# A change to a kernel

A Trainium2 kernel in raw Bass. Each change is traced through the code before it is run; then its result is given, and at the end why.

## The inputs

From the reference program:

~~~python
D_MODEL = 2048
BATCH = 1
SEQ = 256
DEPTH = 1
GRID_W = 64
D_ATTN = D_MODEL // 2
HEAD_DIM = 128
N_ATTN_HEADS = D_ATTN // HEAD_DIM
WIN_R = 8
WIN_C = 16
D_REC = D_MODEL - D_ATTN
REC_BLOCKS = 8
REC_BLOCK_W = D_REC // REC_BLOCKS
CONV_W = 4
C_RG = 8.0
D_IN_PROJ = 3 * D_ATTN + 2 * D_REC
D_FF = -(-8 * D_MODEL // (3 * 256)) * 256
D_PLE = 256
EPS = 1e-6
NEG_INF = -1e9
GLA_HEADS = 4
GLA_DK = 64
GLA_DV = 128
GLA_GATE_RANK = 16
GLA_TAU = 16.0
GLA_CHUNK = 64
DIL_HEADS = 12
DIL_PATTERNS = ((128, 1), (512, 4), (2048, 16))
ROPE_THETA = 500000.0
ROPE_DIM = HEAD_DIM // 4
MASK_VALUE = -1e30
PEER_HEADS = 8
PEER_NKEYS = 128
PEER_NEXPERTS = PEER_NKEYS * PEER_NKEYS
PEER_QDIM = 256
PEER_TOPK = 16
PEER_TOKEN_BLOCK = 128
GLA_QK_W = GLA_HEADS * GLA_DK
GLA_V_W = GLA_HEADS * GLA_DV
DIL_W = DIL_HEADS * HEAD_DIM
MIX_W = GLA_V_W + DIL_W
IN_SPLITS = (GLA_QK_W, GLA_QK_W, GLA_V_W, GLA_GATE_RANK, GLA_GATE_RANK, GLA_V_W, DIL_W, DIL_W, DIL_W)
IN_W = sum(IN_SPLITS)
def setup_inputs(seed=0):
    out = dict(first_inputs(seed))
    for name, value in second_inputs(seed + 1).items():
        if name != "x":
            out[name + "_2"] = value
    return out
def setup_inputs(seed=0):
    import zlib
    import numpy as np
    out = dict(_drawn_inputs(seed))
    spreads = {}
    factors = {'rpb': 4.123,
     'b_rg_a': 8.0,
     'b_rg_i': 8.0,
     'g_attn_out': 3.862,
     'g_rec_out': 3.746,
     'g_mix_post': 2.938,
     'g_ffn_pre': 3.043,
     'g_ffn_post': 3.99,
     'g_ple_pre': 7.586,
     'g_ple_post': 4.067,
     'norm1_g_2': 5.567,
     'gla_up_f_2': 3.262,
     'gla_bias_f_2': 6.991,
     'gla_up_b_2': 3.577,
     'gla_bias_b_2': 7.076,
     'gla_out_g_2': 25.692,
     'q_norm_g_2': 8.0,
     'k_norm_g_2': 8.0,
     'norm2_g_2': 33.68}
    for name, (base, spread) in spreads.items():
        noise = np.random.default_rng([zlib.crc32(name.encode()), seed]).standard_normal(out[name].shape)
        drawn = base * np.exp(spread * noise) if base else spread * noise
        out[name] = jnp.asarray(drawn.astype(out[name].dtype))
    for name, factor in factors.items():
        out[name] = (out[name] * factor).astype(out[name].dtype)
    return out
~~~

## The kernel

This version passes the check below. Parts that the changes do not touch are left out, as marked.

~~~python
import numpy as np
import concourse.bass as bass
from concourse import mybir
from contextlib import ExitStack
F32 = mybir.dt.float32
F32R = mybir.dt.float32r
U32 = mybir.dt.uint32
ALU = mybir.AluOpType
ACT = mybir.ActivationFunctionType
AX = mybir.AxisListType
P = 128
T = 256
TT = T // P
D = 2048
KB = D // P
DFF = 5632
FB = DFF // P
EPS = 1e-6
NCH = 512
HD = 128
SCALE = HD ** -0.5
HEADS1 = 8
HEADS2 = 12
# ... lines 24 to 35 left out
def after(name, pieces):
    return 4 * ROUND0[name] + pieces
# ... lines 38 to 50 left out
def shape_constants():
# ... lines 52 to 68 left out
    col = np.arange(64)
# ... lines 70 to 74 left out
    times = (gap <= 64).astype(np.float32) + (gap % 4 == 0) + (gap % 16 == 0)
    times = times.reshape(TT, P, T).transpose(1, 0, 2).astype(np.float32)
    dil = np.stack([np.where(times == 0, -1e30, 0.0), times], 1).astype(np.float32)
    return c, band, dil
def build(nc, stream, cols, cons, band, dil, x, rpb, w_gates, gains, p_t, w_proj, w_gd, up_fb,
          qk_gain, sub_keys, spill, out):
    ctx = ExitStack()
    with ctx:
# ... lines 83 to 90 left out
        X_AT = 8032
# ... lines 92 to 102 left out
        W_AT = RING_AT + 40960
        assert base + W_AT + 131072 <= nc.sbuf_usable_end, (base, nc.sbuf_usable_end)
        xh = place("xh", [P, KB, T], X_AT, F32R)
# ... lines 106 to 111 left out
        Z_AT = W_AT + 40960
# ... lines 113 to 115 left out
        def col(name, i, n=1):
            o, _ = COLS[name]
            return cols_sb[:, o + i:o + i + n]
        ident, ones, iota = con("ident"), con("ones"), con("iota")
        def st(i, n=1):
            return small[:, i:i + n]
        ps = ctx.enter_context(nc.psum_tensor("ps", [P, 8, 512], F32))
        loaded = [sem(f"loaded{k}") for k in range(4)]
        hi_done, unit_used, half_used = sem("hi_done"), sem("unit_used"), sem("half_used")
        lo_done = [sem(f"lo_done{k}") for k in range(4)]
        free_d, free_a = sem("free_d"), sem("free_a")
        x_hi, x_lo = sem("x_hi"), sem("x_lo")
        dch, ach = sem("dve_chain"), sem("act_chain")
        got_const, got_x, got_wg, got_bias, got_gain = (sem(n) for n in (
# ... lines 130 to 134 left out
        conv_done, gates_done, tanh_done, decay_done, z_done, sqrt_done, gelu_done = (
# ... lines 136 to 138 left out
        at_s, at_b, at_m, at_e, at_p, at_t, at_c, at_o, at_f = (sem(n) for n in (
            "scores_done", "bias_added", "max_done", "exp_done", "probs_ready", "probs_turned",
            "probs_copied", "heads_done", "heads_copied"))
        mo_sq, mo_sum, mo_ms, mo_rt, mo_ready = (sem(n) for n in (
# ... lines 143 to 165 left out
        xc = place("xc", [P, 8, T], Z_AT + 8320)
        q_t = place("q_t", [P, 8, T], Z_AT + 8320 + 8192)
        k_t = place("k_t", [P, 8, T], Z_AT + 8320 + 2 * 8192)
        v_n = place("v_n", [P, TT, 1024], Z_AT + 8320 + 3 * 8192)
        yg = place("yg", [P, 8, T], Z_AT + 8320 + 4 * 8192)
        th_a = place("th_a", [P, 2, 8, T], Z_AT + 8320 + 5 * 8192)
        th_i = place("th_i", [P, 2, 8, T], Z_AT + 8320 + 7 * 8192)
        band_sb = place("band_sb", [P, 64], Z_AT + 8320 + 9 * 8192)
        mo_r = place("mo_r", [P, 2, T], Z_AT + 8320 + 9 * 8192 + 256)
        wg = place("wg", [P, 32, P], W_AT + 16384)
        bias = place("bias", [P, HEADS1, TT, T], W_AT + 16384)
        t_z1 = place("t_z1", [P, 8, T], W_AT + 32768)
        attn_t = place("attn_t", [P, 8, T], W_AT + 32768)
        A1 = Z_AT + 8320 + 5 * 8192
        at1 = [place(f"at1_{i}", [P, 2, TT, T], A1 + 4096 * i) for i in range(3)]
# ... lines 181 to 193 left out
        NM, SM, SI = 16, 24, 32
        LAMW = 40
        CSP = 104
# ... lines 197 to 203 left out
        qn, kn, vn = (place(n, [P, TT, HEADS2 * HD], Z_AT + 12288 * k)
                      for k, n in enumerate(("qn", "kn", "vn")))
        qk_n = (qn, kn)
        GZ = Z_AT + 36864
# ... lines 208 to 224 left out
        q_t2 = place("q_t2", [P, HEADS2, T], W_AT + 16384)
        k_t2 = place("k_t2", [P, HEADS2, T], W_AT + 28672)
        dil_sb = place("dil_sb", [P, 2, TT, T], GZ + 12288)
        at2 = [place(f"at2_{i}", [P, 2, TT, T], GZ + 16384 + 4096 * i) for i in range(3)]
# ... lines 229 to 250 left out
        class Chain:
# ... lines 252 to 261 left out
            def wait(self):
                self.eng.wait_ge(self.s, self.value())
            def link(self, ins):
                self.inc(ins)
                self.wait()
            def enter(self, reg, per):
                self.reg, self.per, self.k = reg, per, 0
            def leave(self, times):
# ... lines 270 to 275 stand in the diff
            nth = 1 if (d, c) in ((0, 2), (1, 1)) else 0
            return ps[:, 4 + c % 2 + 2 * nth, half * T:(half + 1) * T]
        def out_part(b):
            return b // 2 % 2, 2 * (b // 4) + b % 2
        def tr_slot(s):
            return ps[:, 4 + s % 4, (s // 4) * T:(s // 4) * T + T]
# ... lines 282 to 313 left out
        def _(act):
# ... lines 315 to 319 left out
            def take_hi(i, k, first=False):
                act.wait_ge(loaded[k], i * 16 + 16)
                if not first:
                    act.wait_ge(unit_used, i * 4 + (k - 3))
                nc.scalar.activation(hi[:, k, :], raw[:, k, :], ACT.Copy).then_inc(hi_done, 1)
            def norm(n, gain, partial=False):
# ... lines 326 to 335 left out
                for kb in range(KB):
                    act.wait_ge(tr_done, 16 * n + kb + 1)
                    nc.scalar.activation(xh[:, kb, :], tr_slot(kb % 8), ACT.Copy,
                                         scale=col(gain, kb)).then_inc(x_hi, 1)
# ... lines 340 to 342 left out
            nc.scalar.activation(st(LAMW, 16), st(LAMW, 16), ACT.Exp, scale=-1.0).then_inc(soft_e, 1)
# ... lines 344 to 349 left out
            def tanh_group(g, n):
                z, which = g // 2, g % 2
                if n == 0:
                    act.wait_ge(gates_done, g + 1)
# ... lines 354 to 356 left out
                nc.scalar.activation(to, ps[:, 4 + n // 2, (n % 2) * T:(n % 2) * T + T], ACT.Tanh,
                                     scale=0.5, bias=st(BA2 + 16 * which + 8 * z + n))\
                    .then_inc(tanh_done, 1)
            def decay(z, n):
                c, t = 8 * z + n, (t_z0, t_z1)[z]
                if n == 0:
                    act.wait_ge(tanh_done, 16 * z + 8)
                    act.wait_ge(conv_done, 8)
                nc.scalar.activation(t[:, n, :], th_a[:, z, n, :], ACT.Tanh, scale=st(CSP + c),
                                     bias=st(CSP + c)).then_inc(ach, 1)
                chain.n += 1
                chain.wait()
                nc.scalar.activation(th_a[:, z, n, :], th_a[:, z, n, :], ACT.Exp,
                                     scale=st(CSP + 16 + c), bias=st(CSP + 16 + c))\
                    .then_inc(decay_done, 1)
            def root(z):
                t = (t_z0, t_z1)[z]
# ... lines 374 to 401 stand in the diff
                    n = n0 + h
                    act.wait_ge(at_m, n + 1)
                    for qt in range(TT):
                        if times is None:
                            ins = nc.scalar.activation(
                                p_sb_[:, h % 2, qt, :], s_sb[:, h % 2, qt, :], ACT.Exp,
                                bias=st(NM + 2 * (h % 4) + qt),
                                accum_out=st(SM + 2 * (h % 4) + qt))
                        else:
                            ins = nc.scalar.activation(
                                p_sb_[:, h % 2, qt, :], s_sb[:, h % 2, qt, :], ACT.Exp,
                                bias=st(NM + 2 * (h % 4) + qt))
                    ins.then_inc(at_e, 1)
                def copy_turned(h):
                    n = n0 + h
                    act.wait_ge(at_t, n + 1)
                    if h >= 2:
                        act.wait_ge(at_o, n - 1)
                    nc.scalar.activation(pt[:, h % 2, :, :],
                                         ps[:, 6, :].rearrange("p (a b) -> p a b", a=2),
                                         ACT.Copy).then_inc(at_c, 1)
                    if times is not None:
# ... lines 424 to 444 stand in the diff
                per = 22 if name == "down" else 8
                a0 = {"out1": 8, "down": 56}[name]
                def squares(where):
                    pair = where % 2
                    act.wait_ge(unit_used, after(name, per * (where + 1)))
                    if where >= 2:
                        act.wait_ge(free_a, a0 + where - 1)
# ... lines 452 to 455 left out
                    ins.then_inc(free_a, 1)
# ... lines 457 to 473 left out
            def silu(f, s):
                act.wait_ge(unit_used, f * 4 + after("ffn", 2))
                act.wait_ge(prod_done, f - 1) if not isinstance(f, int) or f >= 2 else None
                nc.scalar.activation(sil[:, s, :], t_bank(2 * s), ACT.Silu).then_inc(free_a, 1)
# ... lines 478 to 532 left out
            def log_sigmoid_parts():
                act.wait_ge(g_pe, 2)
                for m in range(4):
                    ins = nc.scalar.activation(g1[:, m, :], tr_slot(4 + m), ACT.Abs,
                                               bias=col("gla_b", m))
# ... lines 538 to 543 left out
            def decays():
# ... lines 545 to 550 left out
                nc.scalar.activation(g4[:], g4[:], ACT.Exp, scale=1.0 / 16).then_inc(g_act, 1)
            def silu_r():
                act.wait_ge(unit_used, after("in2", 24))
                for tt in range(TT):
                    ins = nc.scalar.activation(sra[:, tt, :], ps[:, 2 + tt, :], ACT.Silu)
                ins.then_inc(free_a, 1)
            def qk_squares(c):
                act.wait_ge(unit_used, after("in2", 32 + 8 * c))
# ... lines 559 to 565 left out
                ins.then_inc(free_a, 1)
# ... lines 567 to 576 left out
            def q_copy(h):
                act.wait_ge(qk_turned, h + 1)
                nc.scalar.activation(q_t2[:, h, :], tr_slot(h % 8), ACT.Copy).then_inc(q_copied, 1)
            act.wait_ge(got_in2, 48)
            nc.scalar.activation(wgd_h[:], wgd[:], ACT.Copy).then_inc(g_act, 1)
            tasks = {11: [(log_sigmoid_parts,)], 15: [(decays,)], 27: [(silu_r,)],
                     61: [(qk_root, 0)], 69: [(o_squares,)], 72: [(o_root,)], 83: [(qk_root, 1)]}
            for c in range(6):
                tasks[35 + 8 * c] = [(qk_squares, c)]
            for h in range(HEADS2):
                tasks[75].append((q_copy, h))
            for u in range(96):
                take_hi(ROUND0["in2"] + u // 4, u % 4)
                for f, *a in tasks.get(u, []):
                    f(*a)
            act.wait_ge(g_pe, 7)
            act.dma_start(dil_sb[:], dil).then_inc(got_dil, 16)
            for kb in range(4):
# ... lines 595 to 601 stand in the diff
                    take_hi(i + ROUND0["out2"], k)
            norm(4, "g_n2")
            act.dma_start(spill, hx[:]).then_inc(spilled, 16)
            with act.Fori(0, 8) as i:
                for k in range(4):
                    take_hi(i + ROUND0["query"], k)
            act.wait_ge(spilled, 16)
            def expert_gelu(j, bank):
                act.wait_ge(unit_used, j * 2 + after("peer_down", 2))
                to = gm[:, j, :] if isinstance(j, int) else \
                    gm[:, bass.ds(j, 1), :].rearrange("p a t -> p (a t)")
                nc.scalar.activation(to, t_bank(bank), ACT.Gelu_apprx_tanh).then_inc(free_a, 1)
# ... lines 614 to 635 left out
            act.wait_ge(unit_used, after("peer_up", 0))
            act.dma_start(hx_end[:], spill).then_inc(got_h, 16)
            def up_round(i, first=False, half=0):
                for k in range(4):
                    if not first:
                        act.wait_ge(unit_used, i * 4 + after("peer_up", k - 3))
# ... lines 642 to 644 left out
                    nc.scalar.activation(hg_h[:, k, :], h, ACT.Copy).then_inc(hh_done, 1)
# ... lines 646 to 656 left out
        def _(dve):
# ... lines 658 to 660 left out
            def norm(n, gain):
# ... lines 662 to 669 left out
                for kb in range(KB):
                    dve.wait_ge(x_hi, 16 * BUILD[n] + kb + 1)
                    V.scalar_tensor_tensor(out=xl[:, kb, :], in0=tr_slot(kb % 8),
                                           scalar=col(gain, kb), in1=xh[:, kb, :].bitcast(F32),
                                           op0=ALU.mult, op1=ALU.subtract).then_inc(x_lo, 1)
# ... lines 675 to 694 left out
            V.tensor_scalar(st(BA2, 32), col("b_a", 0, 32), 0.5, None, ALU.mult).then_inc(dch, 1)
            chain.n += 3
            chain.wait()
            V.memset(st(LAMW), 0.0).then_inc(soft_c, 1)
            norm(0, "g_mix")
            def block_copy(b, to, scale=None):
                dve.wait_ge(unit_used, after("in1", 2 * b + 2))
                if scale is None:
                    ins = V.tensor_copy(to, t_bank(b % 4))
                else:
                    ins = V.tensor_scalar(to, t_bank(b % 4), scale, None, ALU.mult)
                ins.then_inc(free_d, 1)
                return ins
            for n in range(8):
                block_copy(n, xr[:, n, 2:258])
                dve.wait_ge(free_d, n + 1)
                link(V.tensor_scalar(xc[:, n, :], xr[:, n, 0:T], col("conv_w", n),
                                     col("conv_b", n), ALU.mult, ALU.add))
                for j in range(1, 4):
                    ins = V.scalar_tensor_tensor(out=xc[:, n, :], in0=xr[:, n, j:j + T],
                                                 scalar=col("conv_w", 8 * j + n),
                                                 in1=xc[:, n, :], op0=ALU.mult, op1=ALU.add)
                    if j < 3:
# ... lines 718 to 751 stand in the diff
                                            op0=ALU.mult, op1=ALU.mult))
                for n in range(8):
                    if z == 0:
                        a, b, o = th_a[:, z, n, :], t[:, n, :], th_i[:, z, n, :]
# ... lines 756 to 766 stand in the diff
                chain.inc(V.tensor_tensor(
# ... lines 768 to 774 stand in the diff
                    dve.wait_ge(at_s, n + 1)
                    if h >= 2:
                        dve.wait_ge(at_e, n - 1)
                    V.tensor_tensor(s_sb[:, h % 2], ps[:, 4 + h % 2, :].rearrange(
                        "p (a b) -> p a b", a=2), bias_of(h), ALU.add).then_inc(at_b, 1)
                    dve.wait_ge(at_b, n + 1)
                    V.tensor_reduce(st(NM + 2 * (h % 4), 2), s_sb[:, h % 2], AX.X, ALU.max,
                                    negate=True).then_inc(at_m, 1)
                def second(h):
                    n = n0 + h
                    dve.wait_ge(at_e, n + 1)
                    sm, si = SM + 2 * (h % 4), SI + 2 * (h % 4)
                    if times is not None:
                        for qt in range(TT):
                            chain.inc(V.scalar_tensor_tensor(
                                out=p_sb_[:, h % 2, qt], in0=p_sb_[:, h % 2, qt], scalar=1.0,
                                in1=times[:, qt], op0=ALU.mult, op1=ALU.mult,
                                accum_out=st(sm + qt)))
                        chain.wait()
                    link(V.reciprocal(st(si, 2), st(sm, 2)))
                    for qt in range(TT):
                        ins = V.tensor_scalar(p_sb_[:, h % 2, qt], p_sb_[:, h % 2, qt],
                                              st(si + qt), None, ALU.mult)
# ... lines 798 to 832 stand in the diff
                                       op1=ALU.subtract).then_inc(x_lo, 1)
            def post_chunks(name, n):
                dve.wait_ge(got_gain, 16 * (n + 1))
                for c in range(4):
                    dve.wait_ge(free_a, {"out1": 8, "down": 56}[name] + c + 1)
                    for tt in range(TT):
# ... lines 839 to 843 left out
                    ins.then_inc(free_d, 1)
                chain.wait()
            def post(n, frees):
                dve.wait_ge(free_d, frees)
# ... lines 848 to 858 left out
            dve.wait_ge(free_a, 12)
            post(0, 30)
            norm(1, "g_ffn")
            def hidden(f, s, first=False):
                dve.wait_ge(unit_used, f * 4 + after("ffn", 4))
                dve.wait_ge(free_a, f + 13)
# ... lines 865 to 871 left out
                V.tensor_tensor(hid_l[:, bass.ds(f, 1), :].rearrange("p a t -> p (a t)")
# ... lines 873 to 875 left out
                                ALU.subtract).then_inc(free_d, 1)
                dve.wait_ge(free_d, f + 31)
# ... lines 878 to 924 left out
                chain.inc(V.tensor_tensor_scan(o, con("scan"), a, 0.0, ALU.mult, ALU.add))
# ... lines 926 to 1012 left out
            def states(d):
                dve.wait_ge(g_pe, 5 + d)
                for n in range(3):
                    c = n if d == 0 else 3 - n
                    for half in range(2):
                        at, m = inc_at(d, c, half), 2 * d + half
                        for hd in range(2):
                            rows = slice(64 * hd, 64 * hd + 64)
                            add = at[rows, hd * P:(hd + 1) * P]
# ... lines 1022 to 1031 left out
                    if n < 2:
                        chain.wait()
# ... lines 1034 to 1065 left out
            n_copy(9, lambda tt: vn[:, tt, NCH:2 * NCH])
            for h in range(HEADS2):
                dve.wait_ge(qk_turned, HEADS2 + h + 1)
                V.tensor_copy(k_t2[:, h, :], tr_slot((HEADS2 + h) % 8)).then_inc(k_copied, 1)
            n_copy(10, lambda tt: vn[:, tt, 2 * NCH:3 * NCH])
            for kb in range(4):
                dve.wait_ge(x_hi, 80 + kb + 1)
                V.scalar_tensor_tensor(out=xl[:, kb, :], in0=tr_slot(kb), scalar=col("g_gla", kb),
                                       in1=xh[:, kb, :].bitcast(F32), op0=ALU.mult,
                                       op1=ALU.subtract).then_inc(x_lo, 1)
            def head_out2(h):
                dve.wait_ge(x_hi, 80 + 4 + h + 1)
# ... lines 1078 to 1084 stand in the diff
                    v = hx[:, tt, c * NCH:(c + 1) * NCH]
                    ins = V.tensor_tensor(v, ps[:, 2 * (c % 2) + tt, :], v, ALU.add)
                    if c == 3:
                        ins.then_inc(h_new, 1)
                if c < 3:
                    ins.then_inc(free_d, 1)
            dve.wait_ge(h_new, 8)
            norm(4, "g_n2")
            for b in range(KB):
                dve.wait_ge(unit_used, after("query", 2 * b + 2))
                V.tensor_copy(qry_t[:, b, :], t_bank(b % 4)).then_inc(free_d, 1)
            for tt in range(TT):
# ... lines 1097 to 1101 left out
                chain.wait()
# ... lines 1103 to 1109 left out
                chain.wait()
                for r in lists:
                    chain.inc(V.max_index(top_u[:, r, 8:16], top[:, r, 8:16], sc_rest[:, r, :]))
            chain.wait()
# ... lines 1114 to 1121 left out
            chain.wait()
# ... lines 1123 to 1126 left out
            chain.wait()
            for r in range(16):
                chain.inc(V.max(best[:, r, 8:16], cand_rest[:, r, :]))
            chain.wait()
# ... lines 1131 to 1170 left out
            def gate(g, i, b):
                dve.wait_ge(gmat_done, i * 16 + (g * T + 8 * b + 8))
                first = i * 16 + 8 * b
# ... lines 1174 to 1239 left out
        def _(pe):
# ... lines 1241 to 1247 left out
            def t_block(i, k0, bank, between=None):
                for half in range(2):
                    k = k0 + half
                    for j in range(8):
                        if j % 4 == 0:
                            ready(i, k, j // 4)
                        kb = 8 * half + j
                        w = [m[:, s, j * P:(j + 1) * P] for m, s in ((hi, k), (lo, k % 2))]
                        ins = exact(t_bank(bank), w, (xh[:, kb, :], xl[:, kb, :]), T,
                                    kb == 0, kb == KB - 1)
                        if j == 3:
                            ins.then_inc(half_used, 1)
                        if j == 7:
                            ins.then_inc(unit_used, 1)
                        if between and j % 4 == 3:
                            between(2 * half + j // 4)
            def n_piece(i, k, pair, kb0, first, last, a=None):
                ah, al = a or (xh, xl)
                for j in range(2):
# ... lines 1267 to 1272 left out
                    ins.then_inc((half_used, unit_used)[j], 1)
            def n_chunk(i, pair):
                for q in range(8):
                    n_piece(i + q // 4, q % 4, pair, 2 * q, q == 0, q == 7)
            def turn(n):
                pe.wait_ge(xn_done, 2 * n + 2)
                b = [0, 2, 3, 4, 6][n]
                for kb in range(KB):
                    if kb >= 4:
                        pe.wait_ge(x_lo, 16 * b + kb - 3)
# ... lines 1283 to 1286 left out
            def plain(out_ap, a, b, start, stop, **kw):
                return M.matmul(out_ap, a, b, start=start, stop=stop, **kw)
            pe.wait_ge(got_const, 32)
            turn(0)
            pe.wait_ge(x_lo, 16)
            def gates(g):
                z, which = g // 2, g % 2
                if g == 0:
                    pe.wait_ge(got_wg, 32)
                    pe.wait_ge(conv_done, 8)
                else:
                    pe.wait_ge(tanh_done, 8 * g)
                for n in range(8):
# ... lines 1300 to 1328 stand in the diff
                    if h >= 2:
                        pe.wait_ge(at_b, n0 + h - 1)
                    for qt in range(TT):
                        ins = plain(ps[:, 4 + h % 2, qt * T:(qt + 1) * T],
                                    q_of(h)[:, qt * P:(qt + 1) * P], k_of(h), True, True)
                    ins.then_inc(at_s, 1)
                def turned(h):
                    pe.wait_ge(at_p, n0 + h + 1)
                    if h:
                        pe.wait_ge(at_c, n0 + h)
                    for kt in range(TT):
                        for qt in range(TT):
                            ins = M.transpose(
                                ps[:, 6, kt * T + qt * P:kt * T + (qt + 1) * P],
                                p_sb_[:, h % 2, qt, kt * P:(kt + 1) * P], ident)
                    ins.then_inc(at_t, 1)
                def heads_out(h):
                    pe.wait_ge(at_c, n0 + h + 1)
                    if h:
                        exp_sem(h)
                    for kt in range(TT):
# ... lines 1350 to 1369 stand in the diff
                    free(c)
                    n_chunk(r0 + 2 * c, c % 2)
            def both(d0, a0):
                def free(c):
                    if c >= 2:
                        pe.wait_ge(free_d, d0 + c - 1)
                        pe.wait_ge(free_a, a0 + c - 1)
                return free
            pe.wait_ge(x_lo, 32)
            pe.wait_ge(free_a, 8)
# ... lines 1380 to 1382 left out
            pe.wait_ge(x_lo, 48)
            pe.wait_ge(free_a, 12)
            r0 = ROUND0["ffn"]
            with pe.Fori(0, FB // 2) as i:
                for s in range(2):
                    pe.wait_ge(free_a, i * 2 + (11 + s))
                    t_block(i * 2 + (r0 + s), 0, 2 * s)
                    pe.wait_ge(free_d, i * 2 + (29 + s))
                    t_block(i * 2 + (r0 + s), 2, 2 * s + 1)
            pe.wait_ge(free_d, 74)
            pe.wait_ge(free_a, 56)
            r0 = ROUND0["down"]
            with pe.Fori(0, 2) as i:
                for c in range(2):
                    pe.wait_ge(free_d, i * 2 + (73 + c))
                    pe.wait_ge(free_a, i * 2 + (55 + c))
# ... lines 1399 to 1403 left out
            pe.wait_ge(x_lo, 64)
            pe.wait_ge(got_ple, 32)
            r0 = ROUND0["gate"]
            for c in range(4):
                if c >= 2:
                    pe.wait_ge(free_a, 60 + c - 1)
                    pe.wait_ge(ple_free, c - 1)
                else:
                    pe.wait_ge(free_d, 78)
                    pe.wait_ge(free_a, 60)
# ... lines 1414 to 1485 left out
            def turn_qk(which):
                pe.wait_ge(qk_ready, which + 1)
                for h in range(HEADS2):
                    n = HEADS2 * which + h
                    if n >= 4:
                        if n - 4 < HEADS2:
                            pe.wait_ge(q_copied, n - 3)
                        else:
                            pe.wait_ge(k_copied, n - 3 - HEADS2)
# ... lines 1495 to 1502 left out
            for n in range(11):
                for s_, v_ in zip((free_d, free_a), waits[n]):
# ... lines 1505 to 1515 left out
            pe.wait_ge(k_copied, HEADS2)
            for kb in range(4):
                for tt in range(TT):
                    ins = M.transpose(tr_slot(kb)[:, tt * P:(tt + 1) * P],
                                      o_n[:, tt, kb * P:(kb + 1) * P], ident)
# ... lines 1521 to 1529 stand in the diff
                if c >= 2:
                    pe.wait_ge(free_d, 92 + c - 1)
                n_chunk(r0 + 2 * c, c % 2)
            turn(4)
            pe.wait_ge(x_lo, 112)
            for b in range(KB):
                if b >= 4:
                    pe.wait_ge(free_d, 95 + b - 3)
                t_block(ROUND0["query"] + b // 2, 2 * (b % 2), b % 4)
            def scores_of_keys(tt):
                for r in range(16):
                    ins = plain(ps[:, 4 + r // 4, (r % 4) * P:(r % 4 + 1) * P],
                                qry_t[:, r, tt * P:(tt + 1) * P], keys_t[:, r, :], True, True)
                ins.then_inc(key_scores, 1)
            pe.wait_ge(free_d, 111)
# ... lines 1545 to 1547 left out
            def down_blocks(i, between=None):
                for j in range(4):
                    pe.wait_ge(free_a, i * 4 + (71 + j - 3))
# ... lines 1551 to 1578 left out
            def up_piece(i, k, half, first=False, last=False, between=None):
                pe.wait_ge(hl_done, i * 4 + (k + 1))
                for n in range(2):
                    ready(i + r0, k, n)
                    for tt in range(TT):
# ... lines 1584 to 1587 left out
                        if tt == 1:
                            ins.then_inc((half_used, unit_used)[n], 1)
# ... lines 1590 to 1592 left out
            pe.wait_ge(free_a, 71 + 128)
# ... lines 1594 to 1611 left out
def pieces_t(w, blocks):
    w = w.reshape(2, 8, P, -1, P)[:, :, :, blocks]
    return w.transpose(3, 0, 2, 1, 4).reshape(-1, P, PIECE)
def pieces_n(w, first, chunks):
    w = w[:, first:first + chunks * NCH].reshape(-1, 2, P, chunks, NCH)
    return w.transpose(3, 0, 2, 1, 4).reshape(-1, P, PIECE)
def lay_out(x, p, g_mix_pre, w_in, rpb, conv_w, conv_b, w_rg_a, b_rg_a, w_rg_i, b_rg_i, lam,
# ... lines 1619 to 1622 left out
            peer_up_2):
    c, band, dil = shape_constants()
    win, win2 = w_in[0], w_in_2[0]
    gate_up = np.stack([pieces_t(w_ffn_gate[0], np.arange(FB)).reshape(FB, 2, P, PIECE),
                        pieces_t(w_ffn_up[0], np.arange(FB)).reshape(FB, 2, P, PIECE)], 1)
    rest = np.concatenate([win2[:, 512:1024], win2[:, 1056:]], 1)
# ... lines 1629 to 1635 stand in the diff
        pieces_t(peer_w_query_2[0], np.arange(KB)), down.reshape(-1, P, PIECE),
        up.reshape(-1, P, PIECE)])
    assert stream.shape[0] == PIECES
    def columns(*vectors):
        return np.concatenate([v.reshape(-1, P) for v in vectors]).T
    cols = columns(g_mix_pre, g_ffn_pre, g_ple_pre, norm1_g_2, norm2_g_2, g_attn_out, g_rec_out,
                   gla_out_g_2, conv_w, conv_b, b_rg_a, b_rg_i, lam, gla_bias_f_2, gla_bias_b_2)
    col_, row = np.arange(64), np.arange(4)
    gap = col_[None, :] - col_[:, None] + 15
    wide = rpb[0][:, (row[None, :] - row[:, None] + 7)[:, :, None, None],
                  np.clip(gap, 0, 30)[None, None]]
    wide = np.where((gap >= 0) & (gap <= 30), wide, np.zeros((), rpb.dtype))
# ... lines 1648 to 1686 left out
~~~

## The check

Each version is built for the chip and then run in the instruction-level simulator with its race detector on. The run must end, and the outputs must be finite and agree with the reference within bounds. A version can fail by a data race, a semaphore race, a deadlock, NaN or inf, wrong values, a read of memory that it has not written, or a refusal by the build. The simulator fills memory that was never written with NaN and refuses most reads of bytes that still belong to an earlier tile. The race detector takes semaphore waits and drains, with what follows from them, as order. Queue order serves between TensorE's matmuls and transposes, except in the row-tile case below; on another engine it does not order a compute instruction's write after an earlier compute instruction's read, whatever the distance. It also counts as data races, when nothing orders them, two engines on one PSUM bank and 32-partition quadrant, reads included; two matmuls from different row tiles of one tiling mode into one bank and quadrant; and two Pool instructions in which different Q7 cores both read or both write the same 16 partitions, the cores being counted from each operand's start partition. A wait on an engine's compute instruction covers its earlier compute instructions. Most reads of SBUF or PSUM bytes last written under another tensor's name are refused, padding included.

## Change 1, to the kernel above

~~~diff
--- before.py
+++ after.py
@@ -270,6 +270,8 @@
                 assert self.k == self.per, (self.k, self.per)
                 self.n += self.per * times
                 self.reg = None
+        SUM_BANK = (7, 5)
+        MO_U = 61
         def t_bank(b):
             return ps[:, b, 0:T]
         def inc_at(d, c, half):
@@ -374,28 +376,12 @@
                 act.wait_ge(z_done, z + 1)
                 nc.scalar.activation(t[:], t[:], ACT.Sqrt).then_inc(sqrt_done, 1)
             def gelu(b):
-                act.wait_ge(unit_used, after("in1", 66 + 2 * b))
+                act.wait_ge(unit_used, after("in1", 18 + 2 * b))
                 nc.scalar.activation(yg[:, b, :], t_bank(b % 4), ACT.Gelu_apprx_tanh)\
                     .then_inc(free_a, 1)
-            tasks = {}
-            for g, u0 in enumerate((27, 35, 43, 51)):
-                for n in range(8):
-                    tasks.setdefault(u0 + n // 2, []).append((tanh_group, g, n))
-            for z, u0 in enumerate((39, 55)):
-                for n in range(8):
-                    tasks.setdefault(u0 + n // 2, []).append((decay, z, n))
-            tasks.setdefault(66, []).extend([(root, 0), (root, 1)])
-            for b in range(8):
-                tasks.setdefault(2 * b + 69, []).append((gelu, b))
-            for u in range(4, 80):
-                take_hi(u // 4, u % 4)
-                for f, *a in tasks.pop(u, []):
-                    f(*a)
-            for u in sorted(tasks):
-                for f, *a in tasks[u]:
-                    f(*a)
-            act.wait_ge(gates_done, 4)
-            act.dma_start(bias[:], rpb).then_inc(got_bias, 16)
+            def bias_load():
+                act.wait_ge(gates_done, 4)
+                act.dma_start(bias[:], rpb).then_inc(got_bias, 16)
             def attend(n0, heads, slots, times):
                 s_sb, p_sb_, pt = slots
                 def exps(h):
@@ -424,21 +410,47 @@
                         act.wait_ge(at_o, n + 1)
                         nc.scalar.activation(xh[:, 4 + h, :], ps[:, 7, 0:T], ACT.Copy)\
                             .then_inc(x_hi, 1)
-                exps(0)
-                for h in range(heads):
-                    if h + 1 < heads:
-                        exps(h + 1)
-                    copy_turned(h)
-            attend(0, HEADS1, at1, None)
-            for branch in range(2):
+                return exps, copy_turned
+            def mo_root(branch):
                 act.wait_ge(mo_ms, branch + 1)
                 nc.scalar.activation(mo_r[:, branch, :], mo_r[:, branch, :], ACT.Sqrt)\
                     .then_inc(mo_rt, 1)
-            for kb in range(KB):
-                act.wait_ge(mo_ready, 1 + kb // 8)
-                src = attn_t[:, kb, :] if kb < 8 else xc[:, kb - 8, :]
-                nc.scalar.activation(xh[:, kb, :], src, ACT.Copy, scale=col("g_mo", kb))\
-                    .then_inc(x_hi, 1)
+            def mo_split(branch):
+                act.wait_ge(mo_ready, 1 + branch)
+                src, kb0 = ((xc, 8), (attn_t, 0))[branch]
+                for n in range(8):
+                    nc.scalar.activation(xh[:, kb0 + n, :], src[:, n, :], ACT.Copy,
+                                         scale=col("g_mo", kb0 + n)).then_inc(x_hi, 1)
+            exps, copy_turned = attend(0, HEADS1, at1, None)
+            tasks = {}
+            def task(u, *what):
+                tasks.setdefault(u, []).append(what)
+            for g, u0 in enumerate((27, 31, 35, 43)):
+                for n in range(8):
+                    task(u0 + n // 2, tanh_group, g, n)
+            for z, u0 in enumerate((31, 39)):
+                for n in range(8):
+                    task(u0 + n, decay, z, n)
+            for b in range(8):
+                task(2 * b + 21, gelu, b)
+            task(48, bias_load)
+            task(49, root, 0)
+            task(50, root, 1)
+            task(MO_U, mo_root, 0)
+            for h in range(HEADS1 - 2):
+                task(57 + 4 * h, exps, h)
+                task(59 + 4 * h, copy_turned, h)
+            for u in range(4, 80):
+                take_hi(u // 4, u % 4)
+                for f, *a in tasks.get(u, []):
+                    f(*a)
+            for h in (HEADS1 - 2, HEADS1 - 1):
+                exps(h)
+                copy_turned(h)
+            act.wait_ge(unit_used, after("in1", 80))
+            mo_split(0)
+            mo_root(1)
+            mo_split(1)
             act.wait_ge(x_lo, 32)
             act.dma_start(gbc[:], gains[0]).then_inc(got_gain, 16)
             def post_squares(name, n):
@@ -595,7 +607,12 @@
                 act.wait_ge(g_pe, 8 + kb)
                 nc.scalar.activation(xh[:, kb, :], tr_slot(kb), ACT.Copy, scale=col("g_gla", kb))\
                     .then_inc(x_hi, 1)
-            attend(HEADS1, HEADS2, at2, dil_sb)
+            exps, copy_turned = attend(HEADS1, HEADS2, at2, dil_sb)
+            exps(0)
+            for h in range(HEADS2):
+                if h + 1 < HEADS2:
+                    exps(h + 1)
+                copy_turned(h)
             act.dma_start(keys_t[:], sub_keys).then_inc(got_keys, 16)
             with act.Fori(0, 8) as i:
                 for k in range(4):
@@ -718,34 +735,26 @@
                         link(ins)
                     else:
                         ins.then_inc(conv_done, 1)
-            for b in range(8):
-                block_copy(8 + b, q_t[:, b, :], SCALE)
-            for b in range(4):
-                block_copy(16 + b, k_t[:, b, :])
             def z_step(z):
                 t = (t_z0, t_z1)[z]
                 dve.wait_ge(decay_done, 8 * z + 8)
                 dve.wait_ge(tanh_done, 16 * z + 16)
                 dve.wait_ge(conv_done, 8)
-                sq = yg
+                sq = k_t
                 link(V.tensor_tensor(sq[:], th_a[:, z], th_a[:, z], ALU.mult))
                 V.scalar_tensor_tensor(out=t[:], in0=sq[:], scalar=1.0, in1=t[:], op0=ALU.add,
                                        op1=ALU.mult).then_inc(z_done, 1)
                 link(V.scalar_tensor_tensor(out=th_i[:, z], in0=th_i[:, z], scalar=1.0, in1=xc[:],
                                             op0=ALU.add, op1=ALU.mult))
                 dve.wait_ge(z_done, z + 1)
-            z_step(0)
-            for b in range(4, 8):
-                block_copy(16 + b, k_t[:, b, :])
             def v_copy(c):
-                dve.wait_ge(unit_used, after("in1", 56 + 8 * c))
+                dve.wait_ge(unit_used, after("in1", 40 + 8 * c))
                 for tt in range(TT):
                     ins = V.tensor_copy(v_n[:, tt, c * NCH:(c + 1) * NCH], ps[:, 2 * c + tt, :])
                 ins.then_inc(free_d, 1)
-            v_copy(0)
-            z_step(1)
-            v_copy(1)
-            for z in range(2):
+            def qk_copy(m):
+                block_copy(24 + m, (q_t, k_t)[m % 2][:, m // 2, :], None if m % 2 else SCALE)
+            def scan(z):
                 t = (t_z0, t_z1)[z]
                 dve.wait_ge(sqrt_done, z + 1)
                 link(V.scalar_tensor_tensor(out=t[:], in0=t[:], scalar=0.5, in1=th_i[:, z],
@@ -756,11 +765,12 @@
                     else:
                         a, b, o = (m[:, n, ::-1] for m in (th_a[:, z], t, th_i[:, z]))
                     chain.inc(V.tensor_tensor_scan(o, a, b, 0.0, ALU.mult, ALU.add))
-            chain.wait()
-            link(V.tensor_tensor(th_i[:, 0], th_i[:, 0], th_i[:, 1], ALU.add))
-            dve.wait_ge(free_a, 8)
-            link(V.tensor_tensor(xc[:], th_i[:, 0], yg[:], ALU.mult))
-            V.tensor_tensor(th_i[:, 1], xc[:], xc[:], ALU.mult).then_inc(mo_sq, 1)
+                chain.wait()
+            z_step(0)
+            v_copy(0)
+            z_step(1)
+            v_copy(1)
+            qk_copy(0)
             dve.wait_ge(got_bias, 16)
             dve.wait_ge(got_wg, 32)
             for h in range(HEADS1):
@@ -768,7 +778,15 @@
                     bias[:, h].rearrange("p a (r c) -> p (a r) c", c=64),
                     bias[:, h].rearrange("p a (r c) -> p (a r) c", c=64),
                     band_sb[:].unsqueeze(1).to_broadcast([P, 8, 64]), ALU.add))
-            def attend(n0, heads, slots, bias_of, times, copy_out):
+            scan(0)
+            qk_copy(1)
+            scan(1)
+            qk_copy(2)
+            link(V.tensor_tensor(th_i[:, 0], th_i[:, 0], th_i[:, 1], ALU.add))
+            dve.wait_ge(free_a, 8)
+            link(V.tensor_tensor(xc[:], th_i[:, 0], yg[:], ALU.mult))
+            V.tensor_tensor(th_i[:, 1], xc[:], xc[:], ALU.mult).then_inc(mo_sq, 1)
+            def attend(n0, heads, slots, bias_of, times):
                 s_sb, p_sb_, pt = slots
                 def first(h):
                     n = n0 + h
@@ -798,35 +816,44 @@
                         if qt == 0:
                             chain.inc(ins)
                     ins.then_inc(at_p, 1)
-                first(0)
-                for h in range(heads):
-                    if h + 1 < heads:
-                        first(h + 1)
-                    second(h)
-                    if h:
-                        copy_out(h - 1)
-                copy_out(heads - 1)
+                return first, second
             def head_out(h):
                 dve.wait_ge(at_o, h + 1)
                 V.tensor_copy(attn_t[:, h, :], ps[:, 7, 0:T]).then_inc(at_f, 1)
-            chain.wait()
-            attend(0, HEADS1, at1, lambda h: bias[:, h], None, head_out)
-            dve.wait_ge(at_f, HEADS1)
-            dve.wait_ge(at_o, HEADS1)
-            sqa = th_a[:, 1]
-            V.tensor_tensor(sqa, attn_t[:], attn_t[:], ALU.mult).then_inc(mo_sq, 1)
-            for branch in range(2):
+            def mo_mean(branch):
                 dve.wait_ge(mo_sum, branch + 1)
-                V.tensor_scalar(mo_r[:, branch, :], ps[:, 4 + branch, 0:T], 1.0 / 1024, EPS,
+                V.tensor_scalar(mo_r[:, branch, :], ps[:, SUM_BANK[branch], 0:T], 1.0 / 1024, EPS,
                                 ALU.mult, ALU.add).then_inc(mo_ms, 1)
-            for branch in (1, 0):
+            def mo_scale(branch):
                 dve.wait_ge(mo_rt, branch + 1)
                 link(V.reciprocal(mo_r[:, branch, :], mo_r[:, branch, :]))
                 m = (xc, attn_t)[branch]
                 V.tensor_tensor(m[:], m[:], mo_r[:, branch, :].unsqueeze(1).to_broadcast([P, 8, T]),
                                 ALU.mult).then_inc(mo_ready, 1)
-            for kb in range(KB):
-                dve.wait_ge(x_hi, 16 + kb + 1)
+            first, second = attend(0, HEADS1, at1, lambda h: bias[:, h], None)
+            chain.wait()
+            for h in range(HEADS1):
+                if h == 0:
+                    mo_mean(0)
+                elif h < HEADS1 - 1:
+                    qk_copy(2 * h + 2)
+                first(h)
+                if h:
+                    head_out(h - 1)
+                second(h)
+                if h < HEADS1 - 1:
+                    qk_copy(2 * h + 3)
+                if h == 1:
+                    mo_scale(0)
+            head_out(HEADS1 - 1)
+            dve.wait_ge(at_f, HEADS1)
+            dve.wait_ge(at_o, HEADS1)
+            sqa = th_a[:, 1]
+            V.tensor_tensor(sqa, attn_t[:], attn_t[:], ALU.mult).then_inc(mo_sq, 1)
+            mo_mean(1)
+            mo_scale(1)
+            for n, kb in enumerate([*range(8, 16), *range(8)]):
+                dve.wait_ge(x_hi, 16 + n + 1)
                 src = attn_t[:, kb, :] if kb < 8 else xc[:, kb - 8, :]
                 V.scalar_tensor_tensor(out=xl[:, kb, :], in0=src, scalar=col("g_mo", kb),
                                        in1=xh[:, kb, :].bitcast(F32), op0=ALU.mult,
@@ -1078,7 +1105,15 @@
                 V.tensor_tensor(xl[:, 4 + h, :], ps[:, 7, 0:T], xh[:, 4 + h, :].bitcast(F32),
                                 ALU.subtract).then_inc(x_lo, 1)
             dve.wait_ge(got_dil, 16)
-            attend(HEADS1, HEADS2, at2, lambda h: dil_sb[:, 0], dil_sb[:, 1], head_out2)
+            first, second = attend(HEADS1, HEADS2, at2, lambda h: dil_sb[:, 0], dil_sb[:, 1])
+            first(0)
+            for h in range(HEADS2):
+                if h + 1 < HEADS2:
+                    first(h + 1)
+                second(h)
+                if h:
+                    head_out2(h - 1)
+            head_out2(HEADS2 - 1)
             for c in range(4):
                 dve.wait_ge(unit_used, after("out2", 8 * c + 8))
                 for tt in range(TT):
@@ -1300,29 +1335,26 @@
                     ins = plain(ps[:, 4 + n // 2, (n % 2) * T:(n % 2) * T + T],
                                 wg[:, 16 * which + 8 * z + n, :], xc[:, n, :], True, True)
                 ins.then_inc(gates_done, 1)
-            for b in range(24):
-                if b >= 4:
+            for b in range(16):
+                if b >= 12:
+                    pe.wait_ge(free_a, b - 11)
+                elif b >= 4:
                     pe.wait_ge(free_d, b - 3)
                 t_block(b // 2, 2 * (b % 2), b % 4)
-                if b in (11, 15, 19, 23):
-                    gates((b - 11) // 4)
+                if b in (11, 13, 15):
+                    gates((b - 11) // 2)
             for c in range(2):
-                pe.wait_ge(free_d, 22 + 2 * c)
-                n_chunk(12 + 2 * c, c)
-            for b in range(8):
-                if b < 4:
-                    pe.wait_ge(free_d, 25 + b // 2)
-                else:
-                    pe.wait_ge(free_a, b - 3)
-                t_block(16 + b // 2, 2 * (b % 2), b % 4)
+                pe.wait_ge(free_a, 6 + 2 * c)
+                n_chunk(8 + 2 * c, c)
+                if c == 0:
+                    gates(3)
             def sums(branch):
                 pe.wait_ge(mo_sq, branch + 1)
-                if branch == 0:
-                    pe.wait_ge(tanh_done, 32)
                 sq = (th_i, th_a)[branch][:, 1]
                 for n in range(8):
-                    ins = plain(ps[:, 4 + branch, 0:T], ones, sq[:, n, :], n == 0, n == 7)
-                return ins
+                    ins = plain(ps[:, SUM_BANK[branch], 0:T], ones, sq[:, n, :], n == 0,
+                                n == 7)
+                ins.then_inc(mo_sum, 1)
             def attend(n0, heads, slots, q_of, k_of, v_of, exp_sem):
                 _, p_sb_, pt = slots
                 def scores(h):
@@ -1350,20 +1382,30 @@
                         ins = plain(ps[:, 7, 0:T], v_of(h, kt), pt[:, h % 2, kt, :], kt == 0,
                                     kt == TT - 1)
                     ins.then_inc(at_o, 1)
-                scores(0)
-                scores(1)
-                for h in range(heads):
-                    turned(h)
-                    if h + 2 < heads:
-                        scores(h + 2)
-                    heads_out(h)
+                return scores, turned, heads_out
             pe.wait_ge(tanh_done, 32)
-            attend(0, HEADS1, at1, lambda h: q_t[:, h, :], lambda h: k_t[:, h, :],
-                   lambda h, kt: v_n[:, kt, h * P:(h + 1) * P],
-                   lambda h: pe.wait_ge(at_f, h))
+            scores, turned, heads_out = attend(
+                0, HEADS1, at1, lambda h: q_t[:, h, :], lambda h: k_t[:, h, :],
+                lambda h, kt: v_n[:, kt, h * P:(h + 1) * P], lambda h: pe.wait_ge(at_f, h))
+            for m in range(16):
+                pe.wait_ge(free_d, 9 + m // 2 if m < 4 else 10 + m - 3)
+                t_block(12 + m // 2, 2 * (m % 2), m % 4)
+                if m == 2:
+                    sums(0)
+                if m >= 2 and m % 2 == 0:
+                    pe.wait_ge(free_d, 10 + m)
+                    scores(m // 2 - 1)
+                    if m >= 4:
+                        heads_out(m // 2 - 2)
+                elif m >= 3:
+                    turned((m - 3) // 2)
+            pe.wait_ge(free_d, 26)
+            scores(HEADS1 - 1)
+            heads_out(HEADS1 - 2)
+            turned(HEADS1 - 1)
+            heads_out(HEADS1 - 1)
             pe.wait_ge(at_b, HEADS1)
-            sums(0).then_inc(mo_sum, 1)
-            sums(1).then_inc(mo_sum, 1)
+            sums(1)
             def n_stage(name, free):
                 r0 = ROUND0[name]
                 for c in range(4):
@@ -1521,9 +1563,16 @@
                 ins.then_inc(g_pe, 1)
             pe.wait_ge(x_lo, 84)
             pe.wait_ge(free_d, 92)
-            attend(HEADS1, HEADS2, at2, lambda h: q_t2[:, h, :], lambda h: k_t2[:, h, :],
-                   lambda h, kt: vn[:, kt, h * P:(h + 1) * P],
-                   lambda h: pe.wait_ge(x_lo, 84 + h))
+            scores, turned, heads_out = attend(
+                HEADS1, HEADS2, at2, lambda h: q_t2[:, h, :], lambda h: k_t2[:, h, :],
+                lambda h, kt: vn[:, kt, h * P:(h + 1) * P], lambda h: pe.wait_ge(x_lo, 84 + h))
+            scores(0)
+            scores(1)
+            for h in range(HEADS2):
+                turned(h)
+                if h + 2 < HEADS2:
+                    scores(h + 2)
+                heads_out(h)
             pe.wait_ge(x_lo, 96)
             r0 = ROUND0["out2"]
             for c in range(4):
@@ -1629,7 +1678,8 @@
     down = peer_down_2[0].reshape(P, NKEY, 2, 8, P).transpose(1, 2, 4, 3, 0)
     up = peer_up_2[0].reshape(P, NKEY, 2, PIECE).transpose(2, 1, 0, 3)
     stream = np.concatenate([
-        pieces_t(win, np.r_[24:32, 0:16]), pieces_n(win, 2048, 2), pieces_t(win, np.arange(32, 40)),
+        pieces_t(win, np.r_[24:40]), pieces_n(win, 2048, 2),
+        pieces_t(win, np.stack([np.arange(8), np.arange(8, 16)], 1).reshape(-1)),
         pieces_n(w_out[0], 0, 4), gate_up.reshape(-1, P, PIECE), pieces_n(w_ffn_down[0], 0, 4),
         pieces_n(w_ple_gate[0], 0, 4), pieces_t(win2[:, 0:512], np.arange(4)),
         pieces_n(rest, 0, 11), pieces_n(w_out_2[0], 0, 4),
~~~

### Trace

1. The hunks in order.
 - `SUM_BANK = (7, 5)` and `MO_U = 61` are new.
 - ACT: gelu threshold 66 becomes 18, tasks are rescheduled, `bias_load` becomes a task, `attend` returns closures, and the `mo_*` work is split by branch.
 - The dilated ACT loop moves to its call site.
 - DVE: `sq` moves from `yg` to `k_t`, v copies precede q/k copies, and scans and bias adds interleave with `qk_copy`. The attend loop is fused with q/k copies, `mo_mean` and `mo_scale`, and the xl order is 8..15, 0..7.
 - PE: 16 t blocks, two v chunks, then 16 q/k blocks interleaved with attention. Sums go to banks 7 and 5.
 - The input stream is reordered.

2. Does the stream match the blocks? Blocks 0..15 take win columns 24..39, which are xr then y. Chunks use rounds 8..11 (`n_chunk(8 + 2 * c, c)`). Blocks m use round `12 + m // 2`. `np.stack([arange(8), arange(8,16)],1)` gives 0,8,1,9..., so even m is q and odd m is k, as in `(q_t, k_t)[m % 2][:, m // 2, :]`. Units: 32 + 16 + 32 = 80, unchanged.

3. Thresholds on `unit_used`. gelu(b) reads block 8+b, complete at 2(8+b)+2 = 18+2b. v_copy(c): 32+8(c+1) = 40+8c. `block_copy(24 + m)` waits 50+2m; block m holds units 48+2m and 49+2m. All exact.

4. Banks 0..3. Block 8 waits free_d 5, which is the xr copy of block 4. Block 12 waits free_a 1, gelu(0); block 15 waits 4. Chunk 0 writes banks 0,1 after free_a 6 (blocks 12,13) and chunk 1 after free_a 8. Blocks m=0,1 wait free_d 9 (v_copy(0)), m=2,3 wait 10. m=4 waits 11, qk_copy(0); m=15 waits 22, qk_copy(11). DVE totals 8+2+16 = 26, the old total, so `post(0, 30)` and later constants hold.

5. Gates and tanh. gates(0) follows unit 23 and tanh g0 runs at u=27..30. take_hi(30) needs unit_used 27, which needs block 13's free_a 2, from u=23. gates(1) follows unit 27 and waits tanh_done 8; tanh g1 runs at 31..34, where take_hi(34) needs 31, and block 15 needs gelu(3) at u=27. gates(2) waits 16; take_hi(35) needs 32, already done. tanh g2 ends at u=38, whose take_hi needs 35, inside chunk 0, needing gelu(5) at u=31. gates(3) follows unit 39 and waits 24. tanh g3 runs at 43..46, where take_hi(43) needs 40. No cycle.

6. Decay. z=0 at u=31..38 waits tanh_done 8, complete at u=30. z=1 at 39..46 waits 24, complete at u=38. The intermediate write of `t` and in-place Exp are still separated by `chain.wait()`. t_z0's placement is left out; the old code already wrote part of k_t, and v_n, during its life and used yg as scratch, so the new scratch in k_t is the point to check. Old `block_copy(16 + b, k_t...)` for b=0..3 preceded z_step(0), and b=4..7 preceded the scans, so k_t was independent of both t tensors.

7. Does k_t as scratch race? z_step reads `sq` in the instruction that increments z_done and ends with `dve.wait_ge(z_done, z + 1)`. Thus z_step(1)'s write and qk_copy(1)'s write both follow completed reads. PE reads k_t only after free_d 12. yg is now written only by gelu and read after `dve.wait_ge(free_a, 8)`.

8. Bias and roots. `bias_load` at u=48 waits gates_done 4, so wg is no longer read. DVE waits got_bias after qk_copy(0), which needs unit 50. ACT's roots at 49 and 50 need z_done 1 and 2, both before v_copy(1) on DVE. take_hi(49) and (50) need 46 and 47, in chunk 1. The bias adds join the chain and scan's `chain.wait()` covers them.

9. sums(0) and bank 7. PE waited tanh_done 32, so the tanh reads are done. At m=2 PE waits mo_sq 1; DVE reaches it after qk_copy(2), which needs just block m=2, issued before. The sum's group is closed before heads_out(0) at m=4. Could heads_out(0) overwrite before mo_mean(0) reads? It waits at_c 1, from copy_turned(0), from at_t 1, from `at_p` 1, from DVE second(0), later than mo_mean(0). That completion covers the earlier read.

10. First attention trips. scores(0) waits free_d 12 = qk_copy(0),(1). DVE: mo_mean(0), first(0), second(0), qk_copy(3). ACT exps(0) at u=57 needs unit_used 54, blocks through m=2. Block 3 then turned(0) waits at_p 1; copy_turned(0) at 59 needs 56, block 3 complete. Block 4, then scores(1) waits free_d 14, qk_copy(3), available after second(0). DVE qk_copy(4) and first(1) follow; heads_out(0) feeds head_out(0). At u=61, take_hi needs 58, block 4; mo_root(0) needs mo_ms 1, already set; exps(1) needs at_m 2.

11. Middle trip h=3. exps(3) at u=69 needs 66, block 8 (units 64,65). scores(3) at m=8 waits free_d 18 = qk_copy(7), issued at DVE h=2, and at_b 2. turned(3) at m=9 needs at_p 4; copy_turned(3) at 71 needs 68, block 9 complete, and at_o 2 from heads_out(1) at m=6. heads_out(2) at m=8 needs at_c 3 from u=67 and at_f 2 from DVE h=2. mo_scale(0) at h=1 needs mo_rt from u=61. Progress holds.

12. Last trips. h=5 uses u=77 and 79. exps(6) and copy_turned(6) follow; scores(6) is at m=14 after free_d 24 = qk_copy(13). Block 15, turned(6), then free_d 26 = qk_copy(15), issued after second(6), before first(7). heads_out(6), turned(7) and heads_out(7) meet at_c 7, at_p 8, at_c 8, at_f 7. sums(1) writes bank 5 after at_b 8, hence after its score read, and waits mo_sq 2.

13. Buffers under attention. at1 slots cover th_a[:,0] and half of th_a[:,1] (A1 + 12288). All scans finish by `chain.wait()` before first(0); ACT's p and pt writes follow at_m. attn_t over t_z1 follows scan(1). sqa writes over pt after `at_o` 8. p slot reuse: copy_turned(h-2) precedes exps(h) and waited at_t. s_sb reuse waits at_e h-1.

14. Is the in-place xc scale ordered after its squaring read on DVE? The read raises mo_sq, PE waits it before mo_sum, and DVE waits mo_sum in mo_mean(0). Gates' xc reads are covered by tanh_done 32.

15. Tail. ACT waits unit_used 80 before writing xh[8..15], so no q/k block still reads xh; DVE's xl writes wait x_hi 17.., which inherits this. mo_split(0) handles xc, kb0 8; the xl order matches counts 17..32. mo_root(1) precedes mo_split(1) and mo_mean(1) on DVE precedes the xl loop, so there is no cycle.

16. The dilated sequence matches the former loops on all three engines. `task` is used just before `tasks` is rebound. No new operand form appears; PSUM reads stay on DVE and ACT.

17. Weighing: no fault was met. The riskiest new access is sums(0) in bank 7, shared with heads_out; `pe.wait_ge(at_c, n0 + h + 1)`, through at_p, closes it. The remaining risk lies in left-out placements and in the Pool and load streams. The forecast is that the version passes.

Verdict before the run: it passes the check (chance of passing: 87 in 100).

### Result

The version passed the check.

## Why change 1 passed

A near version deadlocked:

~~~text
DeadlockException: Deadlock detected!
simulate(): machine quiescent with 48 timeline(s) still parked — deadlock:
  core 0 I-14458: parked on SemWait { wait: SyncWait { sync_type: semaphore, id: 107, ant_name: Some("lo_done0"), wait_mode: sem_ge_reg, wait_value: None, wait_reg: Some("SP_tmp_153") }, receive_overhead_ns: 0 }
  core 0 I-237: parked on SemWait { wait: SyncWait { sync_type: semaphore, id: 106, ant_name: Some("half_used"), wait_mode: sem_ge_reg, wait_value: None, wait_reg: Some("Pool_tmp_234") }, receive_overhead_ns: 35 }
[cut]
~~~

From that version to this one:

~~~diff
--- before.py
+++ after.py
@@ -786,5 +786,4 @@
             dve.wait_ge(free_a, 8)
             link(V.tensor_tensor(xc[:], th_i[:, 0], yg[:], ALU.mult))
-            qk_copy(3)
             V.tensor_tensor(th_i[:, 1], xc[:], xc[:], ALU.mult).then_inc(mo_sq, 1)
             def attend(n0, heads, slots, bias_of, times):
@@ -837,12 +836,12 @@
                 if h == 0:
                     mo_mean(0)
-                else:
-                    for m in (2 * h + 2, 2 * h + 3):
-                        if m < 16:
-                            qk_copy(m)
+                elif h < HEADS1 - 1:
+                    qk_copy(2 * h + 2)
                 first(h)
                 if h:
                     head_out(h - 1)
                 second(h)
+                if h < HEADS1 - 1:
+                    qk_copy(2 * h + 3)
                 if h == 1:
                     mo_scale(0)
~~~

The easiest place to break was the order of q/k copies on DVE against the PE block loop. PE issues block m=2, then `if m == 2: sums(0)`, which starts with `pe.wait_ge(mo_sq, branch + 1)`, and issues block m=3 only afterwards. DVE must therefore raise `mo_sq` without needing block 3. In this version it needs only `qk_copy(2)`, whose wait is `unit_used` 54 beyond the round base, met by block 2. `qk_copy(3)`, needing 56, comes after `second(0)`.

The near version put `qk_copy(3)` directly before the instruction with `.then_inc(mo_sq, 1)`. DVE then waits for block 3, while PE waits for `mo_sq` before block 3: a cycle on every schedule. That follows from the code. The message prints `half_used` and `lo_done0` waits in the Pool and SP streams. They are likely followers starved by the stopped PE; the printed part does not name the DVE–PE pair.

The second hunk gives `qk_copy(3)` its new place, before PE's `pe.wait_ge(free_d, 10 + m)` at m=4, which needs 14. It also moves the later odd copies behind `second(h)`. By the printed waits, the near order of those later pairs closes no cycle of its own (not run separately).

On a chip. No chip run of this version is shown, and a pass in the simulator leaves that open.

The trace in hindsight. Step 9 decided it: `mo_sq` is reached "after qk_copy(2), which needs just block m=2, issued before". Step 10 placed `qk_copy(3)` after `second(0)` and matched `scores(1)` to `free_d` 14. Steps 11 and 12 carried this to `free_d` 18, 24 and 26, and all of these recount correctly. The placement of t_z0 in step 6, and the Pool and load streams in step 17, rested on left-out lines. The pass settles these for the simulator's check only.

To carry over. When copies that free or follow PE blocks are interleaved with other DVE work, check for each DVE increment that PE waits on inside its block loop that no earlier DVE wait needs a block PE issues only after that wait.
